# A change to a kernel

A Trainium2 kernel in Tile. Each change is traced through the code before it is run; then its result is given, and at the end why.

## The inputs

From the reference program:

~~~python
D_MODEL = 2048
BATCH = 1
SEQ = 256
DEPTH = 2
GRID_W = 64
CTX_LEN = 256
N_MLA_HEADS = 8
Q_RANK = 512
KV_RANK = 256
QK_NOPE = 128
QK_ROPE = 64
V_HEAD = 128
QK_HEAD = QK_NOPE + QK_ROPE
ATTN_SCALE = QK_HEAD ** -0.5
MLA_IN = Q_RANK + KV_RANK + QK_ROPE
MLA_OUT = N_MLA_HEADS * V_HEAD
Q_BLOCK = 128
ROPE_AXIS = QK_ROPE // 2
ROPE_FREQS = ROPE_AXIS // 2
ROPE_THETA = 10000.0
POOL_WIDTH = D_MODEL // 2
POOL_WINDOWS = (2, 4, 8, 16)
POOL_GROUPS = len(POOL_WINDOWS)
POOL_GROUP = POOL_WIDTH // POOL_GROUPS
IN_WIDTH = MLA_IN + POOL_WIDTH
EVEN_MIX_WIDTH = MLA_OUT + POOL_WIDTH
FOURIER_GROUPS = 4
FOURIER_GROUP = D_MODEL // FOURIER_GROUPS
D_FF = 4 * D_MODEL
EPS = 1e-6
N_EVEN = (DEPTH + 1) // 2
N_ODD = DEPTH // 2
kernel_name = 'hybrid_mla_pool_fourier_dit'
_drawn_inputs = setup_inputs
def setup_inputs(seed: int = 0) -> dict:
    key = jax.random.key(seed)
    ks = jax.random.split(key, 20)
    def nrm(k, shape, scale):
        return jax.random.normal(k, shape, jnp.float32) * scale
    return {
        'x': nrm(ks[0], (BATCH, SEQ, D_MODEL), 1.0),
        'c': nrm(ks[1], (BATCH, D_MODEL), 1.0),
        'ctx': nrm(ks[2], (BATCH, CTX_LEN, D_MODEL), 1.0),
        'c_ctx': nrm(ks[3], (D_MODEL,), 1.0),
        'w_mod': nrm(ks[4], (DEPTH, D_MODEL, 6 * D_MODEL), 0.5 * D_MODEL ** -0.5),
        'b_mod': nrm(ks[5], (DEPTH, 6 * D_MODEL), 0.02),
        'norm1': 1.0 + nrm(ks[6], (DEPTH, D_MODEL), 0.05),
        'norm2': 1.0 + nrm(ks[7], (DEPTH, D_MODEL), 0.05),
        'w_in': nrm(ks[8], (N_EVEN, D_MODEL, IN_WIDTH), D_MODEL ** -0.5),
        'q_norm': 1.0 + nrm(ks[9], (N_EVEN, Q_RANK), 0.05),
        'w_uq': nrm(ks[10], (N_EVEN, Q_RANK, N_MLA_HEADS * QK_HEAD), Q_RANK ** -0.5),
        'kv_norm': 1.0 + nrm(ks[11], (N_EVEN, KV_RANK), 0.05),
        'w_ukv': nrm(ks[12], (N_EVEN, KV_RANK, N_MLA_HEADS * (QK_NOPE + V_HEAD)), KV_RANK ** -0.5),
        'w_pool': nrm(ks[13], (N_EVEN, POOL_GROUPS, POOL_GROUP, POOL_GROUP), POOL_GROUP ** -0.5),
        'pool_scale': 1.0 + nrm(ks[14], (N_EVEN, POOL_WIDTH), 0.1),
        'w_out_even': nrm(ks[15], (N_EVEN, EVEN_MIX_WIDTH, D_MODEL), EVEN_MIX_WIDTH ** -0.5),
        'w_out_odd': nrm(ks[16], (N_ODD, D_MODEL, D_MODEL), D_MODEL ** -0.5),
        'w_mlp1': nrm(ks[17], (DEPTH, D_MODEL, D_FF), D_MODEL ** -0.5),
        'w_mlp2': nrm(ks[18], (DEPTH, D_FF, D_MODEL), D_FF ** -0.5),
        'final_norm': 1.0 + nrm(ks[19], (D_MODEL,), 0.05),
    }
def setup_inputs(seed=0):
    import zlib
    import numpy as np
    out = dict(_drawn_inputs(seed))
    spreads = {}
    factors = {'ctx': 5.174,
     'norm1': 3.855,
     'q_norm': 8.0,
     'w_uq': 2.997,
     'kv_norm': 8.0,
     'pool_scale': 2.755,
     'norm2': 4.68}
    for name, (base, spread) in spreads.items():
        noise = np.random.default_rng([zlib.crc32(name.encode()), seed]).standard_normal(out[name].shape)
        drawn = base * np.exp(spread * noise) if base else spread * noise
        out[name] = __import__('jax').numpy.asarray(drawn.astype(out[name].dtype))
    for name, factor in factors.items():
        out[name] = (out[name] * factor).astype(out[name].dtype)
    return out
~~~

## The kernel

This version passes the check below.

~~~python
import math
from contextlib import ExitStack
import numpy as np
import concourse.bass as bass
import concourse.tile as tile
from concourse import mybir
from concourse._compat import with_exitstack
F32 = mybir.dt.float32
F32R = mybir.dt.float32r
AF = mybir.ActivationFunctionType
ALU = mybir.AluOpType
AX = mybir.AxisListType
P = 128
T = 256
D = 2048
NB = D // P
DFF = 8192
NH = 8
NP = NH // 2
QR = 512
KVR = 256
EPS = 1e-6
SCALE = 192 ** -0.5
WINDOWS = (2, 4, 8, 16)
V_N1 = (0, 16)
V_N2 = (32, 48)
V_FN = 64
V_QN = 80
V_KN = 84
V_PS = 86
V_BM = (94, 190)
V_END = 286
@with_exitstack
def hybrid_dit(ctx: ExitStack, tc: tile.TileContext, xT, ctxT, c2, cb_in, vecs, wmod_s, wmod0, wmod1,
               w_q, w_kv, w_pl, w_uq, w_ukv, w_pool, w_oe, w_oo, w1, w2,
               rope, invc, ident_in, sel_in, dftc, dftn, out):
    nc = tc.nc
    cp = ctx.enter_context(tc.tile_pool(name="cp", bufs=1))
    wp = ctx.enter_context(tc.tile_pool(name="wp", bufs=3))
    mp = ctx.enter_context(tc.tile_pool(name="mp", bufs=2))
    hp = ctx.enter_context(tc.tile_pool(name="hp", bufs=3))
    ap = ctx.enter_context(tc.tile_pool(name="ap", bufs=42))
    sp = ctx.enter_context(tc.tile_pool(name="sp", bufs=10))
    tp = ctx.enter_context(tc.tile_pool(name="tp", bufs=4))
    pp = ctx.enter_context(tc.tile_pool(name="pp", bufs=6, space=bass.MemoryType.PSUM))
    pm = ctx.enter_context(tc.tile_pool(name="pm", bufs=2, space=bass.MemoryType.PSUM))
    def unit(name="u"):
        return ap.tile([P, 512], F32R, name=name, tag="a")
    def funit(name="fu"):
        return ap.tile([P, 512], F32, name=name, tag="a")
    def scr(name="s"):
        return sp.tile([P, T], F32, name=name, tag="s")
    def mmb(name="mm"):
        return pp.tile([P, 512], F32, name=name, tag="mm")
    def msb(name="ms"):
        return pm.tile([P, 512], F32, name=name, tag="ms")
    def tiny(n, name="t"):
        return tp.tile([P, 16], F32, name=name, tag=name)[:, :n]
    def mm(o, l, r, start, stop):
        nc.tensor.matmul(o, l, r, start=start, stop=stop, skip_group_check=True)
    def load(src, n=2048):
        w = wp.tile([P, 2048], F32, name="W", tag="W")
        nc.sync.dma_start(w[:, :n], src)
        return w
    def split(w, lo, n):
        h = hp.tile([P, 1024], F32R, name="H", tag="H")
        l = hp.tile([P, 1024], F32R, name="L", tag="L")
        nc.scalar.copy(h[:, :n], w[:, lo:lo + n])
        nc.vector.tensor_tensor(l[:, :n], w[:, lo:lo + n], h.bitcast(F32)[:, :n], ALU.subtract)
        return h, l
    def weights(src, nk, nn):
        w = load(src, nk * nn)
        per = max(1, 1024 // nn)
        got = []
        for k in range(0, nk, per):
            h, l = split(w, k * nn, min(per, nk - k) * nn)
            for i in range(min(per, nk - k)):
                got.append((h[:, i * nn:(i + 1) * nn], l[:, i * nn:(i + 1) * nn]))
        return got
    def split_act(u, src, n=T):
        nc.scalar.copy(u[:, :n], src)
        nc.vector.tensor_tensor(u[:, n:2 * n], src, u.bitcast(F32)[:, :n], ALU.subtract)
    def gather(ps):
        b = scr("b")
        nc.scalar.copy(b, ps[:, T:])
        s = scr("g")
        nc.vector.tensor_tensor(s, ps[:, :T], b, ALU.add)
        return s
    def mod_tile(src, col):
        w = mp.tile([P, 2048], F32, name="M", tag="M")
        nc.sync.dma_start(w, src)
        nc.vector.scalar_tensor_tensor(w, w, 1.0, cb, ALU.mult, ALU.mult, accum_out=col)
    c2s = cp.tile([P, 32], F32, name="c2s")
    nc.sync.dma_start(c2s, c2)
    vec = cp.tile([P, V_END], F32, name="vec")
    nc.sync.dma_start(vec, vecs)
    eps = cp.tile([P, 1], F32, name="eps")
    nc.gpsimd.memset(eps, EPS)
    ones = {}
    for n in (D, QR, KVR):
        ones[n] = cp.tile([P, P], F32, name=f"ones{n}")
        nc.gpsimd.memset(ones[n], 1.0 / n)
    ident = cp.tile([P, P], F32, name="ident")
    nc.sync.dma_start(ident, ident_in)
    sel = cp.tile([P, 2], F32, name="sel")
    nc.sync.dma_start(sel, sel_in)
    cb = cp.tile([P, D], F32, name="cb")
    ropet = cp.tile([P, 2, T], F32, name="ropet")
    invt = cp.tile([P, 4, T], F32, name="invt")
    x = cp.tile([P, NB, T], F32, name="x")
    mods = [cp.tile([P, 6, NB], F32, name=f"mods{l}") for l in range(2)]
    cmod = cp.tile([P, 2, NB], F32, name="cmod")
    def column(i):
        return vec[:, i:i + 1]
    csil = cp.tile([P, 2, NB], F32, name="csil")
    nc.scalar.activation(csil.rearrange("p a b -> p (a b)"), c2s, AF.Silu)
    cstf = funit("cstf").rearrange("p (k s) -> p k s", s=32)
    nc.gpsimd.memset(cstf, 0.0)
    nc.vector.tensor_copy(cstf[:, :, 0], csil[:, 0])
    nc.vector.tensor_copy(cstf[:, :, 1], csil[:, 1])
    cst = [ap.tile([P, 4, P], F32R, name=f"cst{i}", tag="a") for i in range(4)]
    for i in range(4):
        nc.gpsimd.memset(cst[i].bitcast(F32), 0.0)
        for s in range(2):
            nc.scalar.copy(cst[i][:, :, s], csil[:, s, 4 * i:4 * i + 4])
            nc.vector.tensor_tensor(cst[i][:, :, 2 + s], csil[:, s, 4 * i:4 * i + 4],
                                    cst[i].bitcast(F32)[:, :, s], ALU.subtract)
    def start_mod(ng, which):
        row = mmb("mrow")
        for kt in range(4):
            w = load(wmod_s[which * 4 + ng, kt])
            for lo, n in ((0, 1024), (1024, 512)):
                h, l = split(w, lo, n)
                for i in range(n // 512):
                    kb = lo // 512 + i
                    mm(row, cst[kt][:, kb, :], h[:, i * 512:(i + 1) * 512], kt == 0 and kb == 0, False)
                    mm(row, cst[kt][:, kb, :], l[:, i * 512:(i + 1) * 512], False, False)
            mm(row[:32], cstf[:, 4 * kt + 3, :], w[:, 1536:], False, kt == 3)
        rs = funit("rows")
        nc.scalar.copy(rs, row)
        tr = msb("mtr")
        for j in range(4):
            mm(tr[:, 2 * j:2 * j + 2], rs[:, j * P:(j + 1) * P], sel, True, True)
        bias = vec[:, V_BM[0] + which * NB + 4 * ng:V_BM[0] + which * NB + 4 * ng + 4]
        trv = tr[:, :8].rearrange("p (j s) -> p j s", s=2)
        nc.vector.tensor_tensor(mods[0][:, which, 4 * ng:4 * ng + 4], trv[:, :, 0], bias, ALU.add)
        nc.vector.tensor_tensor(cmod[:, which, 4 * ng:4 * ng + 4], trv[:, :, 1], bias, ALU.add)
    def sumsq(acc, src, first):
        if first:
            nc.scalar.square(acc, src)
        else:
            q = scr("q")
            nc.scalar.square(q, src)
            nc.vector.tensor_tensor(acc, acc, q, ALU.add)
    def rstd(acc, n, w=T):
        ps = msb("var")
        mm(ps[:, :w], ones[n], acc, True, True)
        s = funit("sd")[:, :w]
        r = funit("rs")[:, :w]
        a = funit("nw")[:, :w]
        nc.scalar.activation(s, ps[:, :w], AF.Sqrt, bias=eps)
        nc.vector.reciprocal(r, s)
        nc.vector.tensor_tensor(a, r, r, ALU.mult)
        nc.vector.scalar_tensor_tensor(a, ps[:, :w], EPS, a, ALU.add, ALU.mult)
        nc.vector.tensor_scalar(a, a, -0.5, 1.5, ALU.mult, ALU.add)
        nc.vector.tensor_tensor(r, r, a, ALU.mult)
        return r
    def modulated(src, r, scol, bcol):
        u = unit("h")
        t = scr("xr")
        nc.vector.tensor_tensor(t, src, r, ALU.mult)
        h = scr("hf")
        nc.scalar.activation(u[:, :T], t, AF.Identity, bias=bcol, scale=scol)
        nc.vector.tensor_scalar(h, t, scol, bcol, ALU.mult, ALU.add)
        nc.vector.tensor_tensor(u[:, T:], h, u.bitcast(F32)[:, :T], ALU.subtract)
        return u
    def scales(m, which, norm, lo=0, n=NB):
        v = m[:, which, lo:lo + n]
        nc.vector.scalar_tensor_tensor(v, v, 1.0, vec[:, norm + lo:norm + lo + n], ALU.add, ALU.mult)
    qa = [mmb(f"qa{i}") for i in range(2)]
    ka = [mmb(f"ka{i}") for i in range(3)]
    hx, hc = [], []
    rx = rc = None
    cx = []
    for ng in range(4):
        start_mod(ng, 1)
        if ng == 0:
            for i in range(4):
                nc.sync.dma_start(x[:, 4 * i:4 * i + 4], xT[:, 4 * i:4 * i + 4])
            for i in range(8):
                cx.append(funit("cx").rearrange("p (a b) -> p a b", b=T))
                nc.sync.dma_start(cx[i], ctxT[:, 2 * i:2 * i + 2])
            accx, accc = scr("acx"), scr("acc")
            for i in range(NB):
                sumsq(accx, x[:, i], i == 0)
            for i in range(NB):
                sumsq(accc, cx[i // 2][:, i % 2], i == 0)
            rx = cp.tile([P, T], F32, name="rx")
            rc = cp.tile([P, T], F32, name="rc")
            nc.vector.tensor_copy(rx, rstd(accx, D))
            nc.vector.tensor_copy(rc, rstd(accc, D))
        start_mod(ng, 0)
        scales(mods[0], 1, V_N1[0], 4 * ng, 4)
        scales(cmod, 1, V_N1[0], 4 * ng, 4)
        wkv = weights(w_kv[ng], 4, 384)
        wq = weights(w_q[ng], 4, 512)
        for i in range(4 * ng, 4 * ng + 4):
            hc.append(modulated(cx[i // 2][:, i % 2], rc, cmod[:, 1, i:i + 1], cmod[:, 0, i:i + 1]))
            hx.append(modulated(x[:, i], rx, mods[0][:, 1, i:i + 1], mods[0][:, 0, i:i + 1]))
        for kb in range(4):
            k = 4 * ng + kb
            h, l = wkv[kb]
            for j in range(3):
                js = slice(j * P, (j + 1) * P)
                for s, u in enumerate((hc[k], hx[k])):
                    o = ka[j][:, s * T:(s + 1) * T]
                    mm(o, h[:, js], u[:, :T], k == 0 and s == 0, False)
                    mm(o, h[:, js], u[:, T:], False, False)
                    mm(o, l[:, js], u[:, :T], False, k == NB - 1 and s == 1)
            h, l = wq[kb]
            for j in range(4):
                js = slice(j * P, (j + 1) * P)
                o = qa[j // 2][:, (j % 2) * T:(j % 2 + 1) * T]
                mm(o, h[:, js], hx[k][:, :T], k == 0 and j % 2 == 0, False)
                mm(o, h[:, js], hx[k][:, T:], False, False)
                mm(o, l[:, js], hx[k][:, :T], False, k == NB - 1 and j % 2 == 1)
    nc.sync.dma_start(ropet, rope)
    nc.sync.dma_start(invt, invc)
    nc.sync.dma_start(cb, cb_in)
    nc.scalar.activation(cb, cb, AF.Silu)
    acck = funit("acck")
    q = funit("kq")
    nc.scalar.square(acck, ka[0])
    nc.scalar.square(q, ka[1])
    nc.vector.tensor_tensor(acck, acck, q, ALU.add)
    rk = rstd(acck, KVR, 512)
    kvh, kvl = [], []
    for j in range(2):
        f = funit("kvf")
        nc.vector.scalar_tensor_tensor(f, ka[j], column(V_KN + j), rk, ALU.mult, ALU.mult)
        kvh.append(unit("kvh"))
        kvl.append(unit("kvl"))
        nc.scalar.copy(kvh[j], f)
        nc.vector.tensor_tensor(kvl[j], f, kvh[j].bitcast(F32), ALU.subtract)
    accq = scr("accq")
    for j in range(4):
        sumsq(accq, qa[j // 2][:, (j % 2) * T:(j % 2 + 1) * T], j == 0)
    rq = rstd(accq, QR)
    ql = []
    for j in range(4):
        f = scr("qf")
        nc.vector.scalar_tensor_tensor(f, qa[j // 2][:, (j % 2) * T:(j % 2 + 1) * T], column(V_QN + j), rq,
                                       ALU.mult, ALU.mult)
        ql.append(unit("ql"))
        split_act(ql[j], f)
    def rotary(s):
        r = scr("rot")
        nc.vector.stream_shuffle(r, s, list(range(16, 32)) + list(range(16)))
        nc.vector.tensor_tensor(s, s, ropet[:, 0], ALU.mult)
        nc.vector.tensor_tensor(r, r, ropet[:, 1], ALU.mult)
        nc.vector.tensor_tensor(s, s, r, ALU.add)
    krh, krl = unit("krh"), unit("krl")
    kr = scr("kr")
    nc.scalar.copy(kr, ka[2][:, T:])
    rotary(kr)
    nc.scalar.copy(krh[:, :T], ka[2][:, :T])
    nc.vector.tensor_tensor(krl[:, :T], ka[2][:, :T], krh.bitcast(F32)[:, :T], ALU.subtract)
    nc.scalar.copy(krh[:, T:], kr)
    nc.vector.tensor_tensor(krl[:, T:], kr, krh.bitcast(F32)[:, T:], ALU.subtract)
    def product(ps, wts, j, acts, first, last):
        js = slice(j * P, (j + 1) * P)
        n = len(wts)
        for k in range(n):
            h, l = wts[k]
            mm(ps, h[:, js], acts[k], first and k == 0, False)
            mm(ps[:, T:], l[:, js], acts[k][:, :T], False, last and k == n - 1)
    def narrow(o, wts, j, acts, first, last):
        js = slice(j * P, (j + 1) * P)
        n = len(wts)
        for k in range(n):
            h, l = wts[k]
            mm(o, h[:, js], acts[k][:, :T], first and k == 0, False)
            mm(o, h[:, js], acts[k][:, T:], False, False)
            mm(o, l[:, js], acts[k][:, :T], False, last and k == n - 1)
    def linear(src, kts, acts, evac, half=False, extra=None):
        if half:
            bank = [mmb() for _ in range(2)]
            ps = [bank[j // 2][:, (j % 2) * T:(j % 2 + 1) * T] for j in range(4)]
        else:
            ps = [mmb() for _ in range(4)]
        for i, kt in enumerate(kts):
            wts = weights(src(kt), 4, 512)
            if extra:
                extra()
            for k in (0, 2):
                first, last = i == 0 and k == 0, i == len(kts) - 1 and k == 2
                for j in range(4):
                    part = acts[4 * kt + k:4 * kt + k + 2]
                    if half:
                        narrow(ps[j], wts[k:k + 2], j, part, first and j % 2 == 0, last and j % 2 == 1)
                    else:
                        product(ps[j], wts[k:k + 2], j, part, first, last)
                    if last:
                        evac(j, ps[j])
    attn = []
    def project(pr):
        wuq = weights(w_uq[pr], 4, 384)
        wkv = weights(w_ukv[pr], 2, 512)
        qn, kn, vt = [], [], []
        ps = mmb("qn")
        pr_ = mmb("qr")
        narrow(pr_[:, :T], wuq, 2, ql, True, True)
        for j in range(2):
            o = ps[:, j * T:(j + 1) * T]
            narrow(o, wuq, j, ql, j == 0, j == 1)
            qn.append(unit("qn"))
        for j in range(2):
            split_act(qn[j], ps[:, j * T:(j + 1) * T])
        s = scr("qrs")
        nc.scalar.copy(s, pr_[:, :T])
        rotary(s)
        qr = unit("qr")
        split_act(qr, s)
        for j in range(2):
            js = slice(j * P, (j + 1) * P)
            ps = mmb("kn")
            for k in range(2):
                h, l = wkv[k]
                mm(ps, h[:, js], kvh[k], k == 0, False)
                mm(ps, h[:, js], kvl[k], False, False)
                mm(ps, l[:, js], kvh[k], False, k == 1)
            kh, kl = unit("knh"), unit("knl")
            nc.scalar.copy(kh, ps)
            nc.vector.tensor_tensor(kl, ps, kh.bitcast(F32), ALU.subtract)
            kn.append((kh, kl))
        for tb in range(2):
            ps = mmb("v")
            for half in range(2):
                ts = slice((2 * tb + half) * P, (2 * tb + half + 1) * P)
                o = ps[:, half * T:(half + 1) * T]
                for k in range(2):
                    h, l = wkv[k]
                    mm(o, kvh[k][:, ts], h[:, T:], k == 0 and half == 0, False)
                    mm(o, kvl[k][:, ts], h[:, T:], False, False)
                    mm(o, kvh[k][:, ts], l[:, T:], False, k == 1 and half == 1)
            vh, vl = unit("vh"), unit("vl")
            nc.scalar.copy(vh, ps)
            nc.vector.tensor_tensor(vl, ps, vh.bitcast(F32), ALU.subtract)
            vt.append((vh, vl))
        return qn, qr, kn, vt
    def attend(pr, proj):
        qn, qr, kn, vt = proj
        for j in range(2):
            rows = slice(j * 64, (j + 1) * 64)
            kh, kl = kn[j]
            pt = []
            for qb in range(2):
                qh, qlo = slice(qb * P, (qb + 1) * P), slice(T + qb * P, T + (qb + 1) * P)
                ps = mmb("sc")
                mm(ps, qn[j][:, qh], kh, True, False)
                mm(ps, qn[j][:, qh], kl, False, False)
                mm(ps, qn[j][:, qlo], kh, False, False)
                mm(ps, qr[rows, qh], krh[rows], False, False)
                mm(ps, qr[rows, qh], krl[rows], False, False)
                mm(ps, qr[rows, qlo], krh[rows], False, True)
                mx, sm, rs = tiny(1, "mx"), tiny(1, "sm"), tiny(1, "rc")
                nc.vector.reduce_max(mx, ps, axis=AX.X)
                nc.vector.tensor_scalar(mx, mx, -SCALE, None, ALU.mult)
                p = funit("p")
                nc.scalar.activation(p, ps, AF.Exp, bias=mx, scale=SCALE, accum_out=sm)
                nc.vector.reciprocal(rs, sm)
                nc.vector.tensor_scalar(p, p, rs, None, ALU.mult)
                pt.append(p)
            po = mmb("pv")
            for kk in range(2):
                tr = msb("tr")
                for half in range(2):
                    for qb in range(2):
                        kb = 2 * kk + half
                        nc.tensor.transpose(tr[:, half * T + qb * P:half * T + (qb + 1) * P],
                                            pt[qb][:, kb * P:(kb + 1) * P], ident)
                for half in range(2):
                    u = unit("pu")
                    split_act(u, tr[:, half * T:(half + 1) * T])
                    vh, vl = vt[kk]
                    vs = slice(half * T + j * P, half * T + (j + 1) * P)
                    mm(po[:, :T], vh[:, vs], u[:, :T], kk == 0 and half == 0, False)
                    mm(po[:, :T], vh[:, vs], u[:, T:], False, False)
                    mm(po[:, :T], vl[:, vs], u[:, :T], False, kk == 1 and half == 1)
            o = unit("at")
            split_act(o, po[:, :T])
            attn.append(o)
    pooled = []
    def pool_in(half):
        us = []
        def evac(j, ps):
            pad = funit("pad")
            nc.gpsimd.memset(pad[:, :16], 0.0)
            nc.gpsimd.memset(pad[:, 16 + T:32 + T], 0.0)
            nc.scalar.copy(pad[:, 16:16 + T], ps)
            us.append(pad)
        linear(lambda kt: w_pl[half, kt], range(4), hx, evac, half=True)
        for j, pad in enumerate(us):
            g = 2 * half + j // 2
            w = WINDOWS[g]
            cur, lo, hi, d = pad, 0, 32 + T, 1
            while d < w:
                nxt = funit("win")
                a, b = (1, 0) if d == 1 else (d // 2, d // 2)
                lo, hi = lo + a, hi - b
                nc.vector.tensor_tensor(nxt[:, lo:hi], cur[:, lo - a:hi - a], cur[:, lo + b:hi + b], ALU.add)
                cur = nxt
                d *= 2
            m = scr("mean")
            nc.vector.tensor_tensor(m, cur[:, 16:16 + T], invt[:, g], ALU.mult)
            nc.vector.tensor_tensor(m, m, pad[:, 16:16 + T], ALU.subtract)
            u = unit("pl")
            split_act(u, m)
            pooled.append(u)
    mixed = []
    def pool_out():
        wts = weights(w_pool, 8, 256)
        for g in range(4):
            ps = mmb("po")
            for j in range(2):
                narrow(ps[:, j * T:(j + 1) * T], wts[2 * g:2 * g + 2], j, pooled[2 * g:2 * g + 2], j == 0, j == 1)
            for j in range(2):
                s = scr("ps")
                nc.scalar.mul(s, ps[:, j * T:(j + 1) * T], column(V_PS + 2 * g + j))
                u = unit("mx")
                split_act(u, s)
                mixed.append(u)
    class Mods:
        def __init__(self):
            self.todo = []
        def add(self, l, which, norm=None):
            src = wmod0[which - 2] if l == 0 else wmod1[which]
            for j in range(NB):
                self.todo.append((l, which, norm, j, src[j]))
        def step(self, n=1):
            for _ in range(n):
                if not self.todo:
                    return
                l, which, norm, j, src = self.todo.pop(0)
                mod_tile(src, mods[l][:, which, j:j + 1])
                if j == NB - 1:
                    v = mods[l][:, which]
                    b = V_BM[l] + which * NB
                    nc.vector.tensor_tensor(v, v, vec[:, b:b + NB], ALU.add)
                    if norm is not None:
                        scales(mods[l], which, norm)
    mq = Mods()
    mq.add(0, 2)
    mq.add(0, 4, V_N2[0])
    mq.add(0, 3)
    pj = project(0)
    pool_in(0)
    attend(0, pj)
    pj = project(1)
    pool_in(1)
    attend(1, pj)
    pj = project(2)
    pool_out()
    mq.step(4)
    attend(2, pj)
    pj = project(3)
    mq.step(4)
    attend(3, pj)
    mq.step(8)
    def residual(l, which, stats, half=False):
        def at(ng):
            def evac(j, ps):
                i = 4 * ng + j
                g = mods[l][:, which, i:i + 1]
                if not half:
                    t = scr("rt")
                    nc.scalar.mul(t, ps[:, T:], g)
                nc.vector.scalar_tensor_tensor(x[:, i], ps[:, :T], g, x[:, i], ALU.mult, ALU.add)
                if not half:
                    nc.vector.tensor_tensor(x[:, i], x[:, i], t, ALU.add)
                if stats is not None:
                    sumsq(stats, x[:, i], i == 0)
            return evac
        return at
    def renorm(acc, l, wsc, wsh):
        r = rstd(acc, D)
        return [modulated(x[:, i], r, mods[l][:, wsc, i:i + 1], mods[l][:, wsh, i:i + 1]) for i in range(NB)]
    def stat(name):
        return cp.tile([P, T], F32, name=name)
    acc = stat("acc0")
    ev = residual(0, 2, acc, True)
    feats = attn + mixed
    for ng in range(4):
        linear(lambda kt: w_oe[ng, kt], (2, 3, 0, 1), feats, ev(ng), half=True, extra=lambda: mq.step(2))
    mq.step(99)
    h = renorm(acc, 0, 4, 3)
    def mlp(l, h, acc, every):
        gate = residual(l, 5, acc)
        part = residual(l, 5, None)
        count = [0]
        def extra():
            count[0] += 1
            if count[0] <= NB or count[0] % every == 0:
                mq.step(1)
        for ch in range(4):
            hid = []
            def evac(j, ps):
                s = gather(ps)
                r, f = scr("rl"), scr("hd")
                nc.scalar.activation(r, s, AF.Relu)
                nc.vector.scalar_tensor_tensor(f, s, 0.0, r, ALU.max, ALU.mult)
                u = unit("hid")
                nc.scalar.square(u[:, :T], r)
                nc.vector.tensor_tensor(u[:, T:], f, u.bitcast(F32)[:, :T], ALU.subtract)
                hid.append(u)
            for ng in range(4):
                linear(lambda kt: w1[l, 4 * ch + ng, kt], range(4), h, evac, extra=extra)
            for ng in range(4):
                linear(lambda kt: w2[l, ch, ng, kt], range(4), hid, (gate if ch == 3 else part)(ng), extra=extra)
    mq.add(0, 5)
    mq.add(1, 1, V_N1[1])
    mq.add(1, 0)
    mq.add(1, 2)
    acc = stat("acc1")
    mlp(0, h, acc, 2)
    mq.step(99)
    mq.add(1, 4, V_N2[1])
    mq.add(1, 3)
    wc = load(dftc)
    cw = []
    for i in range(4):
        ch_, cl_ = unit("ch"), unit("cl")
        nc.scalar.copy(ch_, wc[:, i * 512:(i + 1) * 512])
        nc.vector.tensor_tensor(cl_, wc[:, i * 512:(i + 1) * 512], ch_.bitcast(F32), ALU.subtract)
        cw.append((ch_, cl_))
    wn = load(dftn, 1024)
    pos = []
    for i in range(4):
        u = unit("pos")
        split_act(u, wn[:, i * T:(i + 1) * T])
        pos.append(u)
    h = renorm(acc, 1, 1, 0)
    freq = []
    for g in range(4):
        st = []
        for th in range(2):
            hs, ls = slice(th * P, (th + 1) * P), slice(T + th * P, T + (th + 1) * P)
            ps = mmb("f1")
            for k in range(4):
                u = h[4 * g + k]
                wh, wl = cw[k]
                mm(ps, u[:, hs], wh, k == 0, False)
                mm(ps, u[:, hs], wl, False, False)
                mm(ps, u[:, ls], wh, False, k == 3)
            ah = hp.tile([P, 640], F32R, name="ah", tag="H")
            al = hp.tile([P, 640], F32R, name="al", tag="L")
            nc.scalar.copy(ah[:, :512], ps)
            nc.scalar.copy(ah[:, 513:640], ps[:, 1:P])
            nc.scalar.copy(ah[:, 512:513], ps[:, 256:257])
            nc.vector.tensor_tensor(al[:, :512], ps, ah.bitcast(F32)[:, :512], ALU.subtract)
            nc.vector.tensor_copy(al[:, 513:640], al.bitcast(F32)[:, 1:P])
            nc.vector.tensor_copy(al[:, 512:513], al.bitcast(F32)[:, 256:257])
            nc.vector.memset(ah.bitcast(F32)[:, 256:257], 0.0)
            nc.vector.memset(al.bitcast(F32)[:, 256:257], 0.0)
            st.append((ah, al))
        def stage2(o, lo, which, first):
            for th in range(2):
                ah, al = st[th]
                u = pos[2 * which + th]
                ls = slice(lo, lo + P)
                mm(o, ah[:, ls], u[:, :T], first and th == 0, False)
                mm(o, ah[:, ls], u[:, T:], False, False)
                mm(o, al[:, ls], u[:, :T], False, th == 1)
        p0, p1, pmx = mmb("p0"), mmb("p1"), mmb("pmx")
        stage2(p0[:, :T], 0, 0, True)
        stage2(p0[:, T:], 256, 1, False)
        stage2(pmx[:, :T], 512, 0, True)
        stage2(p1[:, :T], 128, 0, True)
        stage2(p1[:, T:], 384, 1, False)
        q0, q1 = scr("q0"), scr("q1")
        nc.scalar.copy(q0, p0[:, T:])
        nc.scalar.copy(q1, p1[:, T:])
        for a, b, op in ((p0, q0, ALU.subtract), (p1, q1, ALU.subtract), (pmx, q0, ALU.add), (p1, q1, ALU.add)):
            f = scr("ff")
            nc.vector.tensor_tensor(f, a[:, :T], b, op)
            u = unit("fr")
            split_act(u, f)
            freq.append(u)
    acc = stat("acc2")
    ev = residual(1, 2, acc)
    for ng in range(4):
        linear(lambda kt: w_oo[ng, kt], range(4), freq, ev(ng), extra=lambda: mq.step(2))
    mq.step(99)
    h = renorm(acc, 1, 4, 3)
    mq.add(1, 5)
    acc = stat("acc3")
    mlp(1, h, acc, 1)
    r = rstd(acc, D)
    for i in range(NB):
        o = scr("o")
        nc.vector.scalar_tensor_tensor(o, x[:, i], column(V_FN + i), r, ALU.mult, ALU.mult)
        nc.sync.dma_start(out[:, i], o)
def _cols(v):
    return v.reshape(-1, P).T
def _pack(w, nn=512, nk=4):
    k, n = w.shape
    t = w.reshape(k // (P * nk), nk, P, n // nn, nn).transpose(3, 0, 2, 1, 4)
    return np.ascontiguousarray(t).reshape(n // nn, k // (P * nk), P, nk * nn)
def _tables():
    n = np.arange(T)
    inv = 10000.0 ** (-2.0 * np.arange(16) / 32)
    inv = inv.astype(np.float32)
    ang = np.concatenate([np.tile((n // 64)[:, None].astype(np.float32) * inv, (1, 2)),
                          np.tile((n % 64)[:, None].astype(np.float32) * inv, (1, 2))], 1)
    sign = np.tile(np.repeat([-1.0, 1.0], 16), 2)
    rope = np.stack([np.tile(np.cos(ang).T, (2, 1)), np.tile((np.sin(ang) * sign).T, (2, 1))], 1)
    cnt = []
    for w in WINDOWS:
        lo, hi = np.clip(n - w // 2, 0, T), np.clip(n + w // 2, 0, T)
        cnt.append(1.0 / (hi - lo))
    invc = np.broadcast_to(np.stack(cnt)[None], (P, 4, T))
    c = np.arange(512)[:, None].astype(np.float64)
    k = np.arange(512)[None]
    dft = np.where(k <= 256, np.cos(2 * np.pi * ((c * k) % 512) / 512),
                   np.sin(2 * np.pi * ((c * (k - 256)) % 512) / 512))
    dftc = dft.reshape(4, P, 512).transpose(1, 0, 2).reshape(P, 2048)
    a = 2 * np.pi * (np.outer(n, n) % T) / T
    s = 1.0 / math.sqrt(T * 512)
    dftn = np.stack([np.cos(a) * s, np.sin(a) * s]).reshape(2, 2, P, T).transpose(2, 0, 1, 3).reshape(P, 1024)
    sel = np.zeros((P, 2))
    sel[:4] = [[1, 0], [0, 1], [1, 0], [0, 1]]
    return [np.ascontiguousarray(t, dtype=np.float32) for t in (rope, invc, np.eye(P), sel, dftc, dftn)]
def _layout(x, c, ctx, c_ctx, w_mod, b_mod, norm1, norm2, w_in, q_norm, w_uq, kv_norm, w_ukv,
            w_pool, pool_scale, w_out_even, w_out_odd, w_mlp1, w_mlp2, final_norm):
    a = {}
    a["xT"] = x[0].T.reshape(NB, P, T).transpose(1, 0, 2)
    a["ctxT"] = ctx[0].T.reshape(NB, P, T).transpose(1, 0, 2)
    a["c2"] = np.concatenate([_cols(c[0]), _cols(c_ctx)], 1)
    a["cb"] = np.broadcast_to(c, (P, D))
    a["vecs"] = np.concatenate([_cols(v) for v in (
        norm1[0], norm1[1], norm2[0], norm2[1], final_norm, q_norm[0], kv_norm[0], pool_scale[0],
        b_mod[0], b_mod[1])], 1)
    a["wmod_s"] = _pack(w_mod[0][:, :2 * D])
    a["wmod0"] = w_mod[0][:, 2 * D:].T.reshape(4, NB, P, D)
    a["wmod1"] = w_mod[1].T.reshape(6, NB, P, D)
    wi = w_in[0]
    a["w_q"] = _pack(wi[:, :512])[0]
    a["w_kv"] = _pack(np.concatenate([wi[:, 512:832], wi[:, 768:832]], 1), 384)[0]
    a["w_pl"] = _pack(wi[:, 832:])
    uq = w_uq[0].reshape(QR, NP, 2, 192)
    uq = np.concatenate([uq[..., :128].reshape(QR, NP, 256), uq[..., 128:].reshape(QR, NP, 128)], 2)
    a["w_uq"] = _pack(uq.reshape(QR, NP * 384), 384)[:, 0]
    ukv = w_ukv[0].reshape(KVR, NP, 2, 2, 128).transpose(0, 1, 3, 2, 4).reshape(KVR, NP * 512)
    a["w_ukv"] = _pack(ukv, 512, 2)[:, 0]
    a["w_pool"] = w_pool[0].reshape(8, P, 256).transpose(1, 0, 2).reshape(P, 2048)
    a["w_oe"] = _pack(w_out_even[0])
    f = np.arange(P)
    perm = np.concatenate([g * 512 + np.concatenate([f, P + f, np.where(f == 0, 256, 512 - f), 384 - f])
                           for g in range(4)])
    a["w_oo"] = _pack(w_out_odd[0][perm])
    a["w1"] = np.stack([_pack(w_mlp1[l]) for l in range(2)])
    a["w2"] = np.stack([np.stack([_pack(w_mlp2[l][i * D:(i + 1) * D]) for i in range(4)]) for l in range(2)])
    for name, t in zip(("rope", "invc", "ident", "sel", "dftc", "dftn"), _tables()):
        a[name] = t
    return {n: np.ascontiguousarray(t) for n, t in a.items()}
def kernel(**inputs):
    import concourse.bacc as _bacc
    from concourse.bass_utils import run_bass_kernel_spmd as _run
    arrays = _layout(**{n: np.asarray(t) for n, t in inputs.items()})
    nc = _bacc.Bacc("TRN2", target_bir_lowering=False, num_devices=1)
    args = [nc.dram_tensor(f"in_{n}", t.shape, mybir.dt.from_np(t.dtype), kind="ExternalInput").ap()
            for n, t in arrays.items()]
    args.append(nc.dram_tensor("out_t", (P, NB, T), F32, kind="ExternalOutput").ap())
    with tile.TileContext(nc) as tc:
        hybrid_dit(tc, *args)
    r = _run(nc, [{f"in_{n}": t for n, t in arrays.items()}], core_ids=[0])
    got = r.results[0]["out_t"].reshape(P, NB, T)
    return np.ascontiguousarray(got.transpose(1, 0, 2).reshape(D, T).T).reshape(1, T, D)
~~~

## The check

Each version is built for the chip and then run in the instruction-level simulator with its race detector on. The run must end, and the outputs must be finite and agree with the reference within bounds. A version can fail by a data race, a semaphore race, a deadlock, NaN or inf, wrong values, a read of memory that it has not written, or a refusal by the build. The simulator fills memory that was never written with NaN and refuses most reads of bytes that still belong to an earlier tile. Tile gives a tile its slot at its first write; tiles of one tag take their slots in the order in which the code first writes them, while other ready work may be reordered; a deadlock over slots is found when the kernel is built.

## Change 1, to the kernel above

~~~diff
--- before.py
+++ after.py
@@ -35,12 +35,14 @@
                w_q, w_kv, w_pl, w_uq, w_ukv, w_pool, w_oe, w_oo, w1, w2,
                rope, invc, ident_in, sel_in, dftc, dftn, out):
     nc = tc.nc
+    ctx.enter_context(tc.manual_schedule(engines={mybir.EngineType.SP}))
     cp = ctx.enter_context(tc.tile_pool(name="cp", bufs=1))
-    wp = ctx.enter_context(tc.tile_pool(name="wp", bufs=3))
+    wp = ctx.enter_context(tc.tile_pool(name="wp", bufs=4))
     mp = ctx.enter_context(tc.tile_pool(name="mp", bufs=2))
-    hp = ctx.enter_context(tc.tile_pool(name="hp", bufs=3))
+    hp = ctx.enter_context(tc.tile_pool(name="hp", bufs=4))
     ap = ctx.enter_context(tc.tile_pool(name="ap", bufs=42))
-    sp = ctx.enter_context(tc.tile_pool(name="sp", bufs=10))
+    sp = ctx.enter_context(tc.tile_pool(name="sp", bufs=8))
+    sq = ctx.enter_context(tc.tile_pool(name="sq", bufs=2))
     tp = ctx.enter_context(tc.tile_pool(name="tp", bufs=4))
     pp = ctx.enter_context(tc.tile_pool(name="pp", bufs=6, space=bass.MemoryType.PSUM))
     pm = ctx.enter_context(tc.tile_pool(name="pm", bufs=2, space=bass.MemoryType.PSUM))
@@ -94,19 +96,17 @@
     nc.sync.dma_start(c2s, c2)
     vec = cp.tile([P, V_END], F32, name="vec")
     nc.sync.dma_start(vec, vecs)
-    eps = cp.tile([P, 1], F32, name="eps")
-    nc.gpsimd.memset(eps, EPS)
+    one = cp.tile([P, P], F32, name="one")
+    nc.gpsimd.memset(one, 1.0)
     ones = {}
     for n in (D, QR, KVR):
-        ones[n] = cp.tile([P, P], F32, name=f"ones{n}")
+        ones[n] = cp.tile([P, 1], F32, name=f"ones{n}")
         nc.gpsimd.memset(ones[n], 1.0 / n)
     ident = cp.tile([P, P], F32, name="ident")
     nc.sync.dma_start(ident, ident_in)
     sel = cp.tile([P, 2], F32, name="sel")
     nc.sync.dma_start(sel, sel_in)
     cb = cp.tile([P, D], F32, name="cb")
-    ropet = cp.tile([P, 2, T], F32, name="ropet")
-    invt = cp.tile([P, 4, T], F32, name="invt")
     x = cp.tile([P, NB, T], F32, name="x")
     mods = [cp.tile([P, 6, NB], F32, name=f"mods{l}") for l in range(2)]
     cmod = cp.tile([P, 2, NB], F32, name="cmod")
@@ -114,6 +114,8 @@
         return vec[:, i:i + 1]
     csil = cp.tile([P, 2, NB], F32, name="csil")
     nc.scalar.activation(csil.rearrange("p a b -> p (a b)"), c2s, AF.Silu)
+    nc.sync.dma_start(cb, cb_in)
+    nc.scalar.activation(cb, cb, AF.Silu)
     cstf = funit("cstf").rearrange("p (k s) -> p k s", s=32)
     nc.gpsimd.memset(cstf, 0.0)
     nc.vector.tensor_copy(cstf[:, :, 0], csil[:, 0])
@@ -129,13 +131,15 @@
         row = mmb("mrow")
         for kt in range(4):
             w = load(wmod_s[which * 4 + ng, kt])
-            for lo, n in ((0, 1024), (1024, 512)):
+            wide = kt % 2
+            for lo, n in ((0, 1024), (1024, 512 if wide else 1024)):
                 h, l = split(w, lo, n)
                 for i in range(n // 512):
                     kb = lo // 512 + i
                     mm(row, cst[kt][:, kb, :], h[:, i * 512:(i + 1) * 512], kt == 0 and kb == 0, False)
                     mm(row, cst[kt][:, kb, :], l[:, i * 512:(i + 1) * 512], False, False)
-            mm(row[:32], cstf[:, 4 * kt + 3, :], w[:, 1536:], False, kt == 3)
+            if wide:
+                mm(row[:32], cstf[:, 4 * kt + 3, :], w[:, 1536:], False, kt == 3)
         rs = funit("rows")
         nc.scalar.copy(rs, row)
         tr = msb("mtr")
@@ -153,26 +157,30 @@
             nc.scalar.square(q, src)
             nc.vector.tensor_tensor(acc, acc, q, ALU.add)
     def rstd(acc, n, w=T):
+        nb = w // P
         ps = msb("var")
-        mm(ps[:, :w], ones[n], acc, True, True)
-        s = funit("sd")[:, :w]
-        r = funit("rs")[:, :w]
-        a = funit("nw")[:, :w]
-        nc.scalar.activation(s, ps[:, :w], AF.Sqrt, bias=eps)
+        for b in range(nb):
+            mm(ps[:, b:b + 1], acc[:, b * P:(b + 1) * P], ones[n][:, :1], True, True)
+        v, s, r, a = tiny(4, "va")[:, :nb], tiny(4, "sd")[:, :nb], tiny(4, "rr")[:, :nb], tiny(4, "nw")[:, :nb]
+        nc.vector.tensor_scalar(v, ps[:, :nb], EPS, None, ALU.add)
+        nc.scalar.activation(s, v, AF.Sqrt)
         nc.vector.reciprocal(r, s)
         nc.vector.tensor_tensor(a, r, r, ALU.mult)
-        nc.vector.scalar_tensor_tensor(a, ps[:, :w], EPS, a, ALU.add, ALU.mult)
+        nc.vector.tensor_tensor(a, a, v, ALU.mult)
         nc.vector.tensor_scalar(a, a, -0.5, 1.5, ALU.mult, ALU.add)
         nc.vector.tensor_tensor(r, r, a, ALU.mult)
-        return r
+        out = msb("rb")
+        for b in range(nb):
+            d = scr("dg")[:, :P]
+            nc.vector.tensor_scalar(d, ident, r[:, b:b + 1], None, ALU.mult)
+            mm(out[:, b * P:(b + 1) * P], one, d, True, True)
+        return out[:, :w]
     def modulated(src, r, scol, bcol):
         u = unit("h")
         t = scr("xr")
-        nc.vector.tensor_tensor(t, src, r, ALU.mult)
-        h = scr("hf")
-        nc.scalar.activation(u[:, :T], t, AF.Identity, bias=bcol, scale=scol)
-        nc.vector.tensor_scalar(h, t, scol, bcol, ALU.mult, ALU.add)
-        nc.vector.tensor_tensor(u[:, T:], h, u.bitcast(F32)[:, :T], ALU.subtract)
+        nc.vector.scalar_tensor_tensor(t, src, scol, r, ALU.mult, ALU.mult)
+        nc.scalar.activation(u[:, :T], t, AF.Identity, bias=bcol)
+        nc.vector.scalar_tensor_tensor(u[:, T:], t, bcol, u.bitcast(F32)[:, :T], ALU.add, ALU.subtract)
         return u
     def scales(m, which, norm, lo=0, n=NB):
         v = m[:, which, lo:lo + n]
@@ -180,60 +188,72 @@
     qa = [mmb(f"qa{i}") for i in range(2)]
     ka = [mmb(f"ka{i}") for i in range(3)]
     hx, hc = [], []
-    rx = rc = None
     cx = []
-    for ng in range(4):
-        start_mod(ng, 1)
-        if ng == 0:
-            for i in range(4):
-                nc.sync.dma_start(x[:, 4 * i:4 * i + 4], xT[:, 4 * i:4 * i + 4])
-            for i in range(8):
-                cx.append(funit("cx").rearrange("p (a b) -> p a b", b=T))
-                nc.sync.dma_start(cx[i], ctxT[:, 2 * i:2 * i + 2])
-            accx, accc = scr("acx"), scr("acc")
-            for i in range(NB):
-                sumsq(accx, x[:, i], i == 0)
-            for i in range(NB):
-                sumsq(accc, cx[i // 2][:, i % 2], i == 0)
-            rx = cp.tile([P, T], F32, name="rx")
-            rc = cp.tile([P, T], F32, name="rc")
-            nc.vector.tensor_copy(rx, rstd(accx, D))
-            nc.vector.tensor_copy(rc, rstd(accc, D))
-        start_mod(ng, 0)
+    def stream_norms():
+        for i in range(4):
+            nc.sync.dma_start(x[:, 4 * i:4 * i + 4], xT[:, 4 * i:4 * i + 4])
+        for i in range(8):
+            cx.append(funit("cx").rearrange("p (a b) -> p a b", b=T))
+            nc.sync.dma_start(cx[i], ctxT[:, 2 * i:2 * i + 2])
+        accx, accc = scr("acx"), scr("acc")
+        for i in range(NB):
+            sumsq(accx, x[:, i], i == 0)
+        for i in range(NB):
+            sumsq(accc, cx[i // 2][:, i % 2], i == 0)
+        r = funit("rxc")
+        nc.scalar.copy(r[:, :T], rstd(accx, D))
+        nc.scalar.copy(r[:, T:], rstd(accc, D))
+        return r[:, :T], r[:, T:]
+    def latents(ng):
         scales(mods[0], 1, V_N1[0], 4 * ng, 4)
         scales(cmod, 1, V_N1[0], 4 * ng, 4)
-        wkv = weights(w_kv[ng], 4, 384)
-        wq = weights(w_q[ng], 4, 512)
-        for i in range(4 * ng, 4 * ng + 4):
-            hc.append(modulated(cx[i // 2][:, i % 2], rc, cmod[:, 1, i:i + 1], cmod[:, 0, i:i + 1]))
-            hx.append(modulated(x[:, i], rx, mods[0][:, 1, i:i + 1], mods[0][:, 0, i:i + 1]))
-        for kb in range(4):
-            k = 4 * ng + kb
-            h, l = wkv[kb]
-            for j in range(3):
-                js = slice(j * P, (j + 1) * P)
-                for s, u in enumerate((hc[k], hx[k])):
-                    o = ka[j][:, s * T:(s + 1) * T]
-                    mm(o, h[:, js], u[:, :T], k == 0 and s == 0, False)
-                    mm(o, h[:, js], u[:, T:], False, False)
-                    mm(o, l[:, js], u[:, :T], False, k == NB - 1 and s == 1)
-            h, l = wq[kb]
-            for j in range(4):
-                js = slice(j * P, (j + 1) * P)
-                o = qa[j // 2][:, (j % 2) * T:(j % 2 + 1) * T]
-                mm(o, h[:, js], hx[k][:, :T], k == 0 and j % 2 == 0, False)
-                mm(o, h[:, js], hx[k][:, T:], False, False)
-                mm(o, l[:, js], hx[k][:, :T], False, k == NB - 1 and j % 2 == 1)
+        wkv = load(w_kv[ng], 1536)
+        wq = load(w_q[ng])
+        for half in range(2):
+            for k in (4 * ng + 2 * half, 4 * ng + 2 * half + 1):
+                hc.append(modulated(cx[k // 2][:, k % 2], rc, cmod[:, 1, k:k + 1], cmod[:, 0, k:k + 1]))
+                hx.append(modulated(x[:, k], rx, mods[0][:, 1, k:k + 1], mods[0][:, 0, k:k + 1]))
+            h, l = split(wkv, 768 * half, 768)
+            for i in range(2):
+                k = 4 * ng + 2 * half + i
+                for j in range(3):
+                    js = slice(i * 384 + j * P, i * 384 + (j + 1) * P)
+                    for s, u in enumerate((hc[k], hx[k])):
+                        o = ka[j][:, s * T:(s + 1) * T]
+                        mm(o, h[:, js], u[:, :T], k == 0 and s == 0, False)
+                        mm(o, h[:, js], u[:, T:], False, False)
+                        mm(o, l[:, js], u[:, :T], False, k == NB - 1 and s == 1)
+            h, l = split(wq, 1024 * half, 1024)
+            for i in range(2):
+                k = 4 * ng + 2 * half + i
+                for j in range(4):
+                    js = slice(i * 512 + j * P, i * 512 + (j + 1) * P)
+                    o = qa[j // 2][:, (j % 2) * T:(j % 2 + 1) * T]
+                    mm(o, h[:, js], hx[k][:, :T], k == 0 and j % 2 == 0, False)
+                    mm(o, h[:, js], hx[k][:, T:], False, False)
+                    mm(o, l[:, js], hx[k][:, :T], False, k == NB - 1 and j % 2 == 1)
+    start_mod(0, 1)
+    rx, rc = stream_norms()
+    start_mod(0, 0)
+    for ng in range(4):
+        if ng < 3:
+            start_mod(ng + 1, 1)
+        latents(ng)
+        if ng < 3:
+            start_mod(ng + 1, 0)
+    ropet = funit("ropet").rearrange("p (a b) -> p a b", b=T)
     nc.sync.dma_start(ropet, rope)
-    nc.sync.dma_start(invt, invc)
-    nc.sync.dma_start(cb, cb_in)
-    nc.scalar.activation(cb, cb, AF.Silu)
+    invt = []
+    for i in range(2):
+        invt += [t for t in [funit("invt")]]
+        nc.sync.dma_start(invt[i].rearrange("p (a b) -> p a b", b=T), invc[:, 2 * i:2 * i + 2])
     acck = funit("acck")
     q = funit("kq")
     nc.scalar.square(acck, ka[0])
     nc.scalar.square(q, ka[1])
     nc.vector.tensor_tensor(acck, acck, q, ALU.add)
-    rk = rstd(acck, KVR, 512)
+    rk = funit("rk")
+    nc.scalar.copy(rk, rstd(acck, KVR, 512))
     kvh, kvl = [], []
     for j in range(2):
         f = funit("kvf")
@@ -245,7 +265,8 @@
     accq = scr("accq")
     for j in range(4):
         sumsq(accq, qa[j // 2][:, (j % 2) * T:(j % 2 + 1) * T], j == 0)
-    rq = rstd(accq, QR)
+    rq = scr("rq")
+    nc.scalar.copy(rq, rstd(accq, QR))
     ql = []
     for j in range(4):
         f = scr("qf")
@@ -256,8 +277,8 @@
     def rotary(s):
         r = scr("rot")
         nc.vector.stream_shuffle(r, s, list(range(16, 32)) + list(range(16)))
-        nc.vector.tensor_tensor(s, s, ropet[:, 0], ALU.mult)
-        nc.vector.tensor_tensor(r, r, ropet[:, 1], ALU.mult)
+        nc.vector.tensor_tensor(s, s, ropet[:, 0, :], ALU.mult)
+        nc.vector.tensor_tensor(r, r, ropet[:, 1, :], ALU.mult)
         nc.vector.tensor_tensor(s, s, r, ALU.add)
     krh, krl = unit("krh"), unit("krl")
     kr = scr("kr")
@@ -369,7 +390,7 @@
                 p = funit("p")
                 nc.scalar.activation(p, ps, AF.Exp, bias=mx, scale=SCALE, accum_out=sm)
                 nc.vector.reciprocal(rs, sm)
-                nc.vector.tensor_scalar(p, p, rs, None, ALU.mult)
+                nc.scalar.mul(p, p, rs)
                 pt.append(p)
             po = mmb("pv")
             for kk in range(2):
@@ -399,7 +420,7 @@
             nc.gpsimd.memset(pad[:, 16 + T:32 + T], 0.0)
             nc.scalar.copy(pad[:, 16:16 + T], ps)
             us.append(pad)
-        linear(lambda kt: w_pl[half, kt], range(4), hx, evac, half=True)
+        linear(lambda kt: w_pl[half, kt], range(4), hx, evac, half=True, extra=lambda: mq.step(R))
         for j, pad in enumerate(us):
             g = 2 * half + j // 2
             w = WINDOWS[g]
@@ -412,7 +433,7 @@
                 cur = nxt
                 d *= 2
             m = scr("mean")
-            nc.vector.tensor_tensor(m, cur[:, 16:16 + T], invt[:, g], ALU.mult)
+            nc.vector.tensor_tensor(m, cur[:, 16:16 + T], invt[g // 2][:, (g % 2) * T:(g % 2 + 1) * T], ALU.mult)
             nc.vector.tensor_tensor(m, m, pad[:, 16:16 + T], ALU.subtract)
             u = unit("pl")
             split_act(u, m)
@@ -425,22 +446,23 @@
             for j in range(2):
                 narrow(ps[:, j * T:(j + 1) * T], wts[2 * g:2 * g + 2], j, pooled[2 * g:2 * g + 2], j == 0, j == 1)
             for j in range(2):
-                s = scr("ps")
-                nc.scalar.mul(s, ps[:, j * T:(j + 1) * T], column(V_PS + 2 * g + j))
                 u = unit("mx")
-                split_act(u, s)
+                sc, o = column(V_PS + 2 * g + j), ps[:, j * T:(j + 1) * T]
+                nc.scalar.mul(u[:, :T], o, sc)
+                nc.vector.scalar_tensor_tensor(u[:, T:], o, sc, u.bitcast(F32)[:, :T], ALU.mult, ALU.subtract)
                 mixed.append(u)
     class Mods:
         def __init__(self):
             self.todo = []
+            self.due = 0.0
         def add(self, l, which, norm=None):
             src = wmod0[which - 2] if l == 0 else wmod1[which]
             for j in range(NB):
                 self.todo.append((l, which, norm, j, src[j]))
-        def step(self, n=1):
-            for _ in range(n):
-                if not self.todo:
-                    return
+        def step(self, n=1.0):
+            self.due += n
+            while self.due >= 1 and self.todo:
+                self.due -= 1
                 l, which, norm, j, src = self.todo.pop(0)
                 mod_tile(src, mods[l][:, which, j:j + 1])
                 if j == NB - 1:
@@ -453,20 +475,23 @@
     mq.add(0, 2)
     mq.add(0, 4, V_N2[0])
     mq.add(0, 3)
+    R = 1.45
+    pool_in(0)
     pj = project(0)
-    pool_in(0)
+    mq.step(2 * R)
+    pj2 = project(1)
+    mq.step(2 * R)
     attend(0, pj)
-    pj = project(1)
     pool_in(1)
-    attend(1, pj)
+    attend(1, pj2)
     pj = project(2)
+    mq.step(2 * R)
+    attend(2, pj)
     pool_out()
-    mq.step(4)
-    attend(2, pj)
+    mq.step(R)
     pj = project(3)
-    mq.step(4)
+    mq.step(2 * R)
     attend(3, pj)
-    mq.step(8)
     def residual(l, which, stats, half=False):
         def at(ng):
             def evac(j, ps):
@@ -486,12 +511,12 @@
         r = rstd(acc, D)
         return [modulated(x[:, i], r, mods[l][:, wsc, i:i + 1], mods[l][:, wsh, i:i + 1]) for i in range(NB)]
     def stat(name):
-        return cp.tile([P, T], F32, name=name)
+        return sq.tile([P, T], F32, name=name, tag="st")
     acc = stat("acc0")
     ev = residual(0, 2, acc, True)
     feats = attn + mixed
     for ng in range(4):
-        linear(lambda kt: w_oe[ng, kt], (2, 3, 0, 1), feats, ev(ng), half=True, extra=lambda: mq.step(2))
+        linear(lambda kt: w_oe[ng, kt], (2, 3, 0, 1), feats, ev(ng), half=True, extra=lambda: mq.step(R))
     mq.step(99)
     h = renorm(acc, 0, 4, 3)
     def mlp(l, h, acc, every):
@@ -500,17 +525,16 @@
         count = [0]
         def extra():
             count[0] += 1
-            if count[0] <= NB or count[0] % every == 0:
-                mq.step(1)
+            mq.step(1 if count[0] <= NB else every)
         for ch in range(4):
             hid = []
             def evac(j, ps):
                 s = gather(ps)
                 r, f = scr("rl"), scr("hd")
                 nc.scalar.activation(r, s, AF.Relu)
-                nc.vector.scalar_tensor_tensor(f, s, 0.0, r, ALU.max, ALU.mult)
+                nc.scalar.square(f, r)
                 u = unit("hid")
-                nc.scalar.square(u[:, :T], r)
+                nc.scalar.copy(u[:, :T], f)
                 nc.vector.tensor_tensor(u[:, T:], f, u.bitcast(F32)[:, :T], ALU.subtract)
                 hid.append(u)
             for ng in range(4):
@@ -521,11 +545,10 @@
     mq.add(1, 1, V_N1[1])
     mq.add(1, 0)
     mq.add(1, 2)
-    acc = stat("acc1")
-    mlp(0, h, acc, 2)
-    mq.step(99)
     mq.add(1, 4, V_N2[1])
     mq.add(1, 3)
+    acc = stat("acc1")
+    mlp(0, h, acc, 0.6)
     wc = load(dftc)
     cw = []
     for i in range(4):
@@ -589,7 +612,7 @@
     acc = stat("acc2")
     ev = residual(1, 2, acc)
     for ng in range(4):
-        linear(lambda kt: w_oo[ng, kt], range(4), freq, ev(ng), extra=lambda: mq.step(2))
+        linear(lambda kt: w_oo[ng, kt], range(4), freq, ev(ng), extra=lambda: mq.step(1))
     mq.step(99)
     h = renorm(acc, 1, 4, 3)
     mq.add(1, 5)
~~~

### Trace

**Step 1. The diff in order.**
- Pools: SP put under `manual_schedule`; W 3→4 slots, H and L 3→4, `sp` 10→8, new `sq` with 2; `ap` stays at 42 and `pp` at 6.
- Constants: `eps`, `ropet` and `invt` leave `cp`; `one` arrives; `ones[n]` shrinks to [P, 1]; the `cb` load moves up.
- `start_mod`: even `kt` split all 2048 columns; only odd `kt` use `cstf`.
- `rstd`: per-token columns, then a broadcast through `one` into a PSUM tile of tag `ms`.
- `modulated`: one op fewer.
- Latents: become functions. `ropet` (1 unit), `invt` (2 units) and `rxc` now come from `ap` tag `a`.
- Softmax scaling goes to ScalarE; `pool_in` calls `mq.step(R)`; `pool_out` writes `u` directly; `Mods` holds a float `due`.
- Order: `pool_in(0)`, `project(0)`, `project(1)`, `attend(0)`, `pool_in(1)`, `attend(1)`, and so on.
- `stat` uses `sq`; the MLP's square is rewritten; the `mq.add(1, 4)` and `mq.add(1, 3)` calls move up, and a `step(99)` goes.

**Step 2. SBUF space.** Is there room? With 32-byte rounding, `cp` is 128+1152+512+96+512+32+8192+16384+768+128+128 = 28032. Then W 32768, M 16384, H and L 32768, `ap` 86016, `sp` 8192, `sq` 2048, `tp` 7 tags × 4 × 64 = 1792. The sum is 208000 bytes. The Trainium skill's SBUF page puts the usable size near 208 KiB. It fits, by about 4,800.

**Step 3. `start_mod`.** For kt=0, `lo` 0 and 1024 with n=1024 give kb 0..3, and `cst[0]` has 4 blocks. For kt=1 and 3, kb 0..2 plus `cstf[:, 4 * kt + 3, :]`. Start is set once, at kt=0 and kb=0, and stop falls at kt=3, which is odd. Every block is covered once.

**Step 4. `rstd`.** `mm(ps[:, b:b + 1], acc[:, b * P:(b + 1) * P], ones[n][:, :1], True, True)` gives 128 tokens on partitions, one column per b. Does start for b=1 destroy column 0? The Trainium skill's PSUM page says that `first_mm` clears bits and leaves data, and each group is a single matmul, so column 0 survives. The second product is ones^T times diag(r), so each row holds r by token: the right broadcast.

Does any VectorE op get two PSUM inputs? `modulated` and the final norm pair SBUF `x` with PSUM `r`; the `kvf` and `qf` lines read PSUM `ka`/`qa`, but `rk` and `rq` were copied to SBUF. At most one each. Tag `ms` holds `var` and `rb`, two slots, and `var` is dead once `v` is written.

**Step 5. `Mods`.** Before `w_oe` the steps sum to 5.8+2.9+2.9+5.8+2.9+1.45+2.9 = 24.65, so `which` 2 (16 tiles) is ready before the first residual. The `w_oe` loop adds 23.2, and `step(99)` empties the rest of 48, leaving about 98.85. The first `extra` of `mlp(0)` therefore drains all 96 queued tiles, before any gate or `renorm` reads them. `mods` is always written first in program order, and M's two slots are released by each tile's own op. `R` and `mq` exist before `pool_in(0)` is called.

**Step 6. Small pools.** `sp` with 8: `accx`, `accc` and one `q`, or `q0`, `q1` and `ff`; never near 8 in program order. `sq`: `acc1` is first written in chunk 3 of the MLP, after `acc0` was read. These close.

**Step 7. Tag `a` in the passing order.** Are 42 units enough? At `pool_in(0)` live units were: hx 16, kvh and kvl 4, ql 4, krh and krl 2, `project(0)` 11 (qn 2, qr 1, kn 4, vt 4), together 37. At j=2 there are 2 pads, 2 `pl`, 2 `win`: 43, one above 42. This is resolved by later work that needs no `a` slot: the two `sc` tiles of `attend(0)`, j=0, come next in tag `mm`, and their matmuls are the last readers of `qn[0]` and the pair `kn[0]`. They free 3 units. So the passing code survives through that escape.

**Step 8. Tag `a` in the new order.** After `pool_in(0)` live: hx 16 (all read again by `pool_in(1)`), `ropet` 1, `invt` second half 1 (the first is dead, as `invt[g // 2]` is index 0 for half 0), kvh and kvl 4, ql 4, krh and krl 2, `pooled` 4. That is 32. `project(0)` asks for qn0, qn1, qr, knh, knl, knh, knl, vh, vl, vh, vl: 11. The total is 43. The tenth, `vh` of tb=1, takes slot 42; `vl` of tb=1 finds none.

**Step 9. Does the escape of step 7 still exist?** What could free a unit:
- hx: needs `pool_in(1)`; ql and kv: `project(3)`; `pooled`: `pool_out`; krh and krl: `attend(3)`. All are later.
- `qn[0]` and `kn[0]` of pair 0: need the `sc` matmuls of `attend(0)`.

Those `sc` tiles now stand behind `project(1)` in tag `mm`, whose tiles are first written in code order. Counting the 6 slots: the bank of pair 0's `v`, tb=1, is held because `nc.vector.tensor_tensor(vl, ps, vh.bitcast(F32), ALU.subtract)` still has to read it. Pair 1's `qr` bank is emptied into `scr("qrs")` and freed. Pair 1's `qn` bank waits on `split_act(qn[j], ...)`, whose unit comes after the blocked `vl`. Its two `kn` banks wait on `kh, kl`, its two `v` banks on `vh, vl`. That is 1 + 1 + 2 + 2 = 6 banks. The first `sc` would be a seventh and gets no slot.

So `vl` waits for a unit that only `sc` can free, `sc` waits for a bank, and the banks wait for units behind `vl`. The ring is closed, and no reordering opens it: every alternative release sits behind the same tags.

**Step 10. Remaining places.** `pool_out` has one PSUM input in its STT, and the second reads `u` in SBUF. The MLP's `f` is relu squared, `u` its rounding, and the rest is the difference; the values stand. `cb` is loaded before its Silu, and `x` before `stream_norms` reads it. The internals of `manual_schedule` are not printed; SP in code order adds no cycle of its own to the ring above.

**Step 11. Weighing.** Arithmetic, operands and SBUF space hold. The slot count of tag `a`, 43 against 42 with the escape through `sc` shut by `project(1)`, is met when the schedule is built, before any value is computed. A deadlock over slots is forecast, certain on every order that respects first-write order.

Verdict before the run: it deadlocks (chance of passing: 10 in 100).

### Result

The version deadlocked.

~~~text
DeadlockException: Deadlock detected!
Tile vl_2217 (needed by I-2219, InstTensorTensor from kernel.py::369) is waiting for a slot of tag 'a' of pool 'ap' (bufs=42); all of that tag's slots are held by h_1239, h_1249, h_1327, h_1337, h_1501, h_1511, h_1589, h_1599, h_555, h_565, h_643, h_653, h_897, h_907, h_985, h_995, invt_1676, knh_2171, knh_2182, knl_2172, knl_2183, krh_1780, krl_1781, kvh_1716, kvh_1722, kvl_1717, kvl_1723, pl_2063, pl_2071, pl_2081, pl_2091, ql_1762, ql_1767, ql_1772, ql_1777, qn_2136, qn_2149, qr_2161, ropet_1672, vh_2199, vh_2216, vl_2200.
Tile sc_2364 (needed by I-2365, InstMatmult from kernel.py::62) is waiting for a slot of tag 'mm' of pool 'pp' (bufs=6); all of that tag's slots are held by kn_2299, kn_2310, qn_2245, v_2203, v_2321, v_2338.
Tile H_2633 (needed by I-2635, InstTensorCopy from kernel.py::70) is waiting for a slot of tag 'H' (without tag= or offset=, a tile's tag is its name) of pool 'hp' (bufs=4); all of that tag's slots are held by H_2508, H_2512, H_2572, H_2576.
Tile W_3240 (needed by I-3241, InstDMACopy from kernel.py::65) is waiting for a slot of tag 'W' (without tag= or offset=, a tile's tag is its name) of pool 'wp' (bufs=4); all of that tag's slots are held by W_2631, W_2692, W_2965, W_2975.
If the tiles on a line above must be live at the same time, raise bufs= for their tag or give some of them another tag.
  line 697, in kernel: with tile.TileContext(nc) as tc:
~~~

## Trying a fix

Steps 8 and 9 found this: `vl_2217` is the 43rd unit against `bufs=42`, and `sc_2364` meets six held banks. Sixteen holders are `h` tiles that only `pool_in(1)` releases; moving it before `project(0)` supplies the slots and keeps `project(1)` ahead of `attend(0)`.

~~~diff
--- before.py
+++ after.py
@@ -478,4 +478,5 @@
     R = 1.45
     pool_in(0)
+    pool_in(1)
     pj = project(0)
     mq.step(2 * R)
@@ -483,5 +484,4 @@
     mq.step(2 * R)
     attend(0, pj)
-    pool_in(1)
     attend(1, pj2)
     pj = project(2)
~~~

After both pool halves, tag `a` holds `ropet` 1, `kvh`/`kvl` 4, `ql` 4, `krh`/`krl` 2 and `pooled` 8, so 19. Two projections make 41, the first `p` 42, and the `sc` matmuls then free three. Banks drain because every projection unit has a slot. `pooled` keeps its order and SBUF space is unchanged. The margin of one slot and faults later in the kernel that the deadlock hid remain the risk. Chance of passing: 85 in 100.

The patched version passed the check.

The run confirms that the new order builds, ends and agrees with the reference; the patched version was not run on a chip. It cures the fault: the 16 `h` units are dead before the projections, and `project(1)` stays ahead of `attend(0)`. It gives up having the work of `pool_in(1)` between `attend(0)` and `attend(1)`. Running `attend(0, pj)` before `project(1)` would still ask for 43 units in `project(0)`, but the `sc` matmuls could then get banks and free three. By reading the code that would also serve; it was not run.

## Why change 1 failed

The rule that decides the case stands under "The check": tiles of one tag take slots in first-write order. A wait is harmless only if the work that frees the slot can still get every slot that it needs itself, in this tag or another. In the first kernel `attend(0, pj)` preceded `project(1)`, and `ropet` and `invt` lay in `cp`, outside tag `a`.

On a chip. The build stops while the instructions are being ordered, so no program exists and nothing reaches a chip.

The trace in hindsight. The forecast of a deadlock was right, and steps 8 and 9 decided it. Both hold, in the count of units and in the count of banks. The space sum of 208000 bytes and the `Mods` sum of 24.65 recount the same. The escape in step 7 is inferred from the code; the first kernel's pass agrees with it but does not show it. Step 10 left the internals of `manual_schedule` unseen; the ring closes without them. The failing build led to no run, so it does not test the values in steps 3 to 5. The patched version keeps those lines and passed.

To carry over. When a change moves a block ahead of the consumer that frees its slots, or moves constants into a shared tag, count the live tiles per tag at the new peak. Where the count exceeds the slots, check whether the releasing instruction can still get every slot it needs, in the same tag or in another, such as a PSUM bank.
